# A change to a kernel

A Trainium2 kernel in raw Bass. Each change is traced through the code before it is run; then its result is given, and at the end why.

## The inputs

From the reference program:

~~~python
D_MODEL = 1024
BATCH = 1
SEQ = 512
DEPTH = 2
GRID_W = 64
CTX_LEN = 256
F32 = jnp.float32
EPS = 1e-6
NEG = -1e30
N_MOD = 9
FFN_RESIDUAL = 0.5
D_FF = 256 * math.ceil(8 * D_MODEL / 3 / 256)
HEAD_DIM = 64
A_Q_HEADS = D_MODEL // (2 * HEAD_DIM)
A_KV_HEADS = max(1, A_Q_HEADS // 4)
WINDOW = 128
BLOCK = 128
ROPE_BASE = 10000.0
R_DIM = 64
R_HEADS = D_MODEL // (2 * R_DIM)
R_CHUNK = 128
R_MIN_EXP = 5.0
A_Q_W = A_Q_HEADS * HEAD_DIM
A_KV_W = A_KV_HEADS * HEAD_DIM
R_W = R_HEADS * R_DIM
Q_WIDTHS = (A_Q_W, R_W, R_W)
KV_WIDTHS = (A_KV_W, A_KV_W, R_W, R_W)
Q_SIDE = sum(Q_WIDTHS)
IN_W = Q_SIDE + sum(KV_WIDTHS)
MIX_W = A_Q_W + R_W
HY_EMB = 33
HY_ORDER = 64
HY_SHORT = 3
HY_MAX_DECAY = math.log(1e-2) / 0.3
HY_MIN_DECAY = math.log(1e-2) / 1.5
N_EVEN = (DEPTH + 1) // 2
N_ODD = DEPTH // 2
kernel_name = 'hybrid_swa_retention_hyena_prefix_dit'
_drawn_inputs = setup_inputs
def setup_inputs(seed: int = 0) -> dict:
    key = jax.random.key(seed)
    ks = iter(jax.random.split(key, 32))
    D = D_MODEL
    def nrm(shape, s):
        return jax.random.normal(next(ks), shape, F32) * s
    expo = jnp.arange(R_HEADS, dtype=F32) + R_MIN_EXP
    decay0 = jnp.log(2.0 ** expo - 1.0)
    return {
        'x': nrm((BATCH, SEQ, D), 1.0),
        'c': nrm((BATCH, D), 1.0),
        'ctx': nrm((BATCH, CTX_LEN, D), 1.0),
        'c_ctx': nrm((D,), 1.0),
        'w_mod': nrm((DEPTH, D, N_MOD * D), 0.5 * D ** -0.5),
        'b_mod': nrm((DEPTH, N_MOD * D), 0.02),
        'norm_pre': 1.0 + nrm((DEPTH, 3, D), 0.02),
        'norm_post': 1.0 + nrm((DEPTH, 3, D), 0.02),
        'ffn_gate': nrm((DEPTH, 2, D, D_FF), D ** -0.5),
        'ffn_up': nrm((DEPTH, 2, D, D_FF), D ** -0.5),
        'ffn_down': nrm((DEPTH, 2, D_FF, D), D_FF ** -0.5),
        'mix_w_in': nrm((N_EVEN, D, IN_W), D ** -0.5),
        'attn_sink': nrm((N_EVEN, A_Q_HEADS), 0.5),
        'ret_decay': decay0 + nrm((N_EVEN, 2, R_HEADS), 0.1),
        'mix_w_out': nrm((N_EVEN, MIX_W, D), MIX_W ** -0.5),
        'hy_w_in': nrm((N_ODD, D, 3 * D), D ** -0.5),
        'hy_b_in': nrm((N_ODD, 3 * D), 0.02),
        'hy_short_w': nrm((N_ODD, HY_SHORT, 3 * D), HY_SHORT ** -0.5),
        'hy_short_b': nrm((N_ODD, 3 * D), 0.02),
        'hy_f0': nrm((N_ODD, HY_EMB, HY_ORDER), HY_EMB ** -0.5),
        'hy_fb0': nrm((N_ODD, HY_ORDER), 0.1),
        'hy_f1': nrm((N_ODD, HY_ORDER, HY_ORDER), HY_ORDER ** -0.5),
        'hy_fb1': nrm((N_ODD, HY_ORDER), 0.1),
        'hy_f2': nrm((N_ODD, HY_ORDER, HY_ORDER), HY_ORDER ** -0.5),
        'hy_fb2': nrm((N_ODD, HY_ORDER), 0.1),
        'hy_f3': nrm((N_ODD, HY_ORDER, 2 * D), 0.05 * HY_ORDER ** -0.5),
        'hy_freq': 1.0 + nrm((N_ODD, HY_ORDER), 0.02),
        'hy_bias': nrm((N_ODD, D), 1.0),
        'hy_w_out': nrm((N_ODD, D, D), D ** -0.5),
    }
def setup_inputs(seed=0):
    import zlib
    import numpy as np
    out = dict(_drawn_inputs(seed))
    spreads = {}
    factors = {'norm_pre': 3.172,
     'norm_post': 5.307,
     'attn_sink': 64.0,
     'hy_b_in': 6.024,
     'hy_short_b': 5.597,
     'hy_fb0': 4.56,
     'hy_fb1': 4.791,
     'hy_fb2': 2.941,
     'hy_freq': 8.0}
    for name, (base, spread) in spreads.items():
        noise = np.random.default_rng([zlib.crc32(name.encode()), seed]).standard_normal(out[name].shape)
        drawn = base * np.exp(spread * noise) if base else spread * noise
        out[name] = jnp.asarray(drawn.astype(out[name].dtype))
    for name, factor in factors.items():
        out[name] = (out[name] * factor).astype(out[name].dtype)
    return out
~~~

## The kernel

This version passes the check below. Parts that the changes do not touch are left out, as marked.

~~~python
from contextlib import ExitStack
import math
import numpy as np
import concourse.bass as bass
from concourse import mybir
F32 = mybir.dt.float32
F32R = mybir.dt.float32r
ALU = mybir.AluOpType
ACT = mybir.ActivationFunctionType
AX = mybir.AxisListType
P = 128
D = 1024
KT = D // P
SEQ = 512
CTX = 256
ALL = SEQ + CTX
D_FF = 2816
FT = D_FF // P
HALF_TILES = (12, 10)
HEAD = 64
# ... lines 21 to 24 left out
RING = 4
BANKS = 4
IN_TILES = 22
MASK_W = 3 * P
HB = 256
POS_TILES = 8
HID = 64
# ... lines 32 to 41 left out
WITH_CTX = AK + AV + RV + RK
ROTATED = [t for t in FIRST if t in AK + AQ + RQ]
FIRST_CTX = FIRST.index(AK[0])
FIRST_SPLITS = [()] + [(n + 3,) for n in range(1, len(FIRST) - 1)] + [()]
# ... lines 46 to 51 stand in the diff
        slots += [(rows, [a], SEQ), (ctx, [a, b], CTX), (rows, [b], SEQ)]
    return slots + [("gate", [t], SEQ) for t in RG[1:]]
SLOTS = make_slots()
LAST_SLOT = {t: s for s, (_, ts, _) in enumerate(SLOTS) for t in ts}
# ... lines 56 to 58 left out
ROT_SLOTS = [s for s, (kind, _, _) in enumerate(SLOTS) if kind == "rot"]
VAL_SLOTS = [s for s, (kind, _, _) in enumerate(SLOTS) if kind in ("val", "val_ctx")]
# ... lines 61 to 91 left out
def stepped(eng, n, body, unrolled=False):
# ... lines 93 to 101 left out
    def __init__(self, src, blocks, cols, mods=None):
        self.src, self.blocks, self.cols, self.mods = src, blocks, cols, mods
        self.first = 0
        self.unrolled = False
# ... lines 106 to 108 left out
    def __init__(self, first, layer, v, steps, who=0, other=None, after=0):
        self.first, self.layer, self.v, self.steps, self.who, self.other = first, layer, v, steps, who, other or {}
        self.after = after
# ... lines 112 to 116 left out
def build(nc, io):
    stages = []
    def stage(name, src, blocks, cols, mods=None):
        s = Stage(src, blocks, cols, mods)
        s.first = stages[-1][1].first + stages[-1][1].blocks if stages else 0
        stages.append((name, s))
        return s
    ffns = []
    for which, half0, half1 in [(0, Mods(2, 0, 2, 6), Mods(8, 0, 1, 4, 1, {0: (8, 0)})), (0, None, None)]:
# ... lines 126 to 129 left out
    for s in (ffns[0][2], ffns[0][3], ffns[1][0], ffns[1][3]):
        s.unrolled = True
    mix_in = stage("mix_in", io["mix_in"], IN_TILES, 1024)
    mix_out = stage("mix_out", io["mix_out"], KT, 1024)
    for which, half0, half1 in [(1, None, Mods(12, 1, 0, 4)), (2, Mods(16, 1, 4, 5, after=1), None)]:
        ffns.append([stage("gu", io["gate_up"][which, 0:24], 24, 1024, half0),
                     stage("dn", io["down_a"][which], 16, 768),
                     stage("gu", io["gate_up"][which, 24:44], 20, 1024, half1),
                     stage("dn", io["down_b"][which], 16, 640)])
# ... lines 139 to 149 stand in the diff
    def cols_of(b):
        return next(s.cols for _, s in stages if s.first <= b < s.first + s.blocks)
    with ExitStack() as ctx:
        def sb(name, shape, dt=F32):
            return ctx.enter_context(nc.sbuf_tensor(name, shape, dt))
        def sem(name):
            return ctx.enter_context(nc.semaphore(name))
        with ExitStack() as r:
            taper = r.enter_context(nc.sbuf_tensor("taper", [P, 4, 2, 512], F32))
            pos = r.enter_context(nc.sbuf_tensor("pos", [P, 512], F32))
# ... lines 160 to 165 left out
        with ExitStack() as r:
            h_hi = r.enter_context(nc.sbuf_tensor("h_hi", [P, KT, SEQ], F32R))
# ... lines 168 to 172 left out
        with ExitStack() as r:
            w_hi = r.enter_context(nc.sbuf_tensor("w_hi", [P, RING, 1024], F32R))
        spare_hi = sb("spare_hi", [P, RING, 1024])
        with ExitStack() as r:
            w_lo = r.enter_context(nc.sbuf_tensor("w_lo", [P, RING, 1024], F32R))
# ... lines 178 to 181 left out
        gain_out = sb("gain_out", [P, 2, 3, 2, KT])
# ... lines 183 to 187 left out
        ident = sb("ident", [P, P])
        ones = sb("ones", [P, P])
        eps = sb("eps", [P, 1])
        prod = sb("prod", [P, 2, SEQ])
        square = sb("square", [P, 2, SEQ])
        sumsq = sb("sumsq", [P, SEQ])
        rms = sb("rms", [P, 4])
# ... lines 195 to 198 left out
        warm = sb("warm", [P, 1])
        fb = sb("fb", [P, 4])
        sink = sb("sink", [P, HEADS])
        ret = sb("ret", [P, 2 * HEADS])
        log_decay = sb("log_decay", [P, 2 * HEADS])
        ls = sb("ls", [P, 6, 2 * HEADS])
# ... lines 205 to 210 stand in the diff
            def __enter__(self):
                scopes.append(ExitStack())
            def __exit__(self, *_):
                scopes.pop().close()
        def rb(name, shape, dt=F32):
            return scopes[-1].enter_context(nc.sbuf_tensor(name, shape, dt))
        with region():
            cx = rb("cx", [P, KT, CTX])
# ... lines 219 to 221 left out
            act_hi = rb("act_hi", [P, 12, SEQ], F32R)
            act_lo = rb("act_lo", [P, 12, SEQ], F32R)
            silu = square
            mod_raw = rb("mod_raw", [P, RING, 1024])
            c_row = rb("c_row", [P, D])
# ... lines 227 to 232 stand in the diff
            aq = rb("aq", [P, 4, SEQ])
            rq = rb("rq", [P, 4, SEQ])
            av = rb("av", [P, ALL // P, P])
# ... lines 236 to 289 left out
        psum = ctx.enter_context(nc.psum_tensor("psum", [P, 8, 512], F32))
        DOWN_BANK, STAT, RBC, MODP, MODT = (4, 3), 4, 5, 6, 7
        SUM_W = 64
        def sums_in(bank, tiles, col=0):
# ... lines 294 to 297 left out
        hi_split, lo_split, block_done, result_read = map(sem, ("hi_split", "lo_split", "block_done", "result_read"))
        silu_ready, act_hi_ready, act_ready = map(sem, ("silu_ready", "act_hi_ready", "act_ready"))
# ... lines 300 to 306 left out
        square_ready, square_used = sem("square_ready"), sem("square_used")
        stat_ready, rms_ready, rinv_ready, wide_ready, rbc_ready = map(
            sem, ("stat_ready", "rms_ready", "rinv_ready", "wide_ready", "rbc_ready"))
        norm_ready, full_ready, h_hi_ready, h_ready, x_ready = map(
            sem, ("norm_ready", "full_ready", "h_hi_ready", "h_ready", "x_ready"))
        stored = sem("stored")
# ... lines 313 to 332 left out
        def wait_slot(eng, s):
            if s in PARTIAL:
                eng.wait_ge(part_done, PARTIAL.index(s) + 1)
            else:
                eng.wait_ge(block_done, RING + mix_in.first + ORDER.index(SLOTS[s][1][-1]) + 1)
        side_loaded, padded, dve_step = sem("side_loaded"), sem("padded"), sem("dve_step")
# ... lines 339 to 341 left out
        scores_ready, scores_read, exp_ready, probs_ready = map(sem, ("scores_ready", "scores_read", "exp_ready", "probs_ready"))
        probs_turned, probs_t_ready, pv_done = map(sem, ("probs_turned", "probs_t_ready", "pv_done"))
# ... lines 344 to 352 left out
        hid_landed, hid_sum, hid_arg, hid_ready = map(sem, ("hid_landed", "hid_sum", "hid_arg", "hid_ready"))
        hid_step = [sem("hid_step0"), sem("hid_step1")]
        f3_landed, dft_landed, taps_sum, taps_ready = map(sem, ("f3_landed", "dft_landed", "taps_sum", "taps_ready"))
        taper_landed = [sem(f"taper_landed{i}") for i in range(4)]
        part_sum, odd_ready, filt_ready = map(sem, ("part_sum", "odd_ready", "filt_ready"))
        bias_landed, bias_in = sem("bias_landed"), sem("bias_in")
        odd_part = spare_hi[:, 2:4, :].rearrange("p b (a c) -> p (b a) c", c=512)
        filt_stored = [sem(f"filt_stored{d}") for d in range(3)]
        z_ready, mid_ready, conv_done, u_t_ready = map(sem, ("z_ready", "mid_ready", "conv_done", "u_t_ready"))
        u_turned, u_ready, filt_loaded = sem("u_turned"), sem("u_ready"), [[sem(f"filt_loaded{c}{d}") for d in range(3)] for c in range(2)]
        waves_loaded = sem("waves_loaded")
# ... lines 364 to 369 stand in the diff
        def _(sp):
            sp.dma_start(pos[:], io["pos"]).then_inc(hid_landed, 16)
            sp.dma_start(hid_w[:], io["hy_f"]).then_inc(hid_landed, 16)
            sp.dma_start(fb[:], io["hy_fb"]).then_inc(hid_landed, 16)
            sp.dma_start(c_cols[:], io["c_cols"]).then_inc(c_loaded, 16)
            sp.dma_start(f3[:], io["hy_f3"]).then_inc(f3_landed, 16)
            sp.dma_start(bias_row[0:1, :], io["hy_bias"]).then_inc(bias_landed, 16)
            for q in range(PAIRS):
                if q >= 4:
                    sp.wait_ge(taps_ready, (2, 7, 8, 6)[q - 4])
                sp.dma_start(taper[:, q % 4], io["decay"][q]).then_inc(taper_landed[q % 4], 16)
                if q == 3:
                    sp.dma_start(dft_f[:], io["dft_f"]).then_inc(dft_landed, 16)
                    sp.dma_start(x[:], io["x"]).then_inc(x_loaded, 16)
            sp.dma_start(c_row[:], io["c_rows"][0]).then_inc(c_row_loaded, 16)
            def load_block(b, rel, first, src):
                slot = (first + rel) % RING
                sp.wait_ge(lo_split, b + 1)
                sp.dma_start(raw[:, slot, 0:src.shape[-1]], src).then_inc(raw_landed[slot], 16)
            def store_filter(some):
                for n in some:
                    c, d = divmod(n, 3)
                    sp.wait_ge(filt_ready, 2 * n + 2)
                    sp.dma_start(filt_dram[c][:, d], made[:, d]).then_inc(filt_stored[d], 16)
            def run_stage(s):
                first = s.first
                def step(i, last):
                    for j in range(4):
                        load_block(first + 4 * i + j, j, first, s.src[4 * i + j])
                if s.blocks % 4 == 0:
                    stepped(sp, s.blocks // 4, step)
                else:
                    for b in range(s.blocks):
                        load_block(first + b, b, first, s.src[b])
# ... lines 404 to 415 left out
            first_stage(ffns[0][0])
            for s in ffns[0][1:] + ffns[1]:
                run_stage(s)
            run_stage(mix_in)
            run_stage(mix_out)
            for ss in ffns[2:4]:
                for s in ss:
# ... lines 423 to 434 stand in the diff
            pe.sem_inc(block_done, RING)
            pe.sem_inc(mod_used, RING)
            def three(out, w, cols, hi, lo, start, stop):
                slot, c = w
                pe.matmul(out, w_hi[:, slot, c:c + P], hi, start=start, stop=False)
                pe.matmul(out, w_hi[:, slot, c:c + P], lo, start=False, stop=False)
                return pe.matmul(out, w_lo[:, slot, c:c + P], hi, start=False, stop=stop)
# ... lines 442 to 454 left out
            def hidden(layer):
                for half in range(2):
# ... lines 457 to 460 left out
                    cols = slice(HB * half, HB * half + HB)
                    pe.matmul(psum[:, half, 0:HB], hid_w[:, layer, :], hid[:, cols] if layer else pos[:, cols],
                              start=True, stop=True).then_inc(hid_sum, 1)
            def make_taps(pairs):
                pe.wait_ge(f3_landed, 16)
                pe.wait_ge(hid_ready, 6)
                for q in pairs:
# ... lines 468 to 472 left out
                    for half in range(2):
                        rows = slice(HID * half, HID * half + HID)
# ... lines 475 to 497 left out
            def quad_hi(b0, p0, h0):
                pe.wait_ge(h_hi_ready, h0 - KT + 1)
                for j in range(4):
                    out, slot = psum[:, (p0 + j) % 4, :], (b0 + j) % RING
                    pe.matmul(out, w_hi[:, slot, 0:P], h_hi[:, 0, :], start=True, stop=False)
                    pe.matmul(out, w_lo[:, slot, 0:P], h_hi[:, 0, :], start=False, stop=False)
            def gate_up(s, T, beside=lambda i: None, paired_done=lambda: None):
                b0, p0 = s.first, at["p"]
                h0 = at["h"]
                together = 4 if s.quad else 2
                def step(i, last):
                    paired = isinstance(i, int) and i == 0
                    if paired:
                        for j in range(together):
                            pe.wait_ge(lo_split, RING + b0 + j + 1)
                            pe.wait_ge(result_read, p0 + j + 1)
                        if together == 4:
                            quad_hi(b0, p0, h0)
                        for k, j in side_by_side(together):
                            if j == 0:
                                pe.wait_ge(h_ready, h0 - KT + k + 1)
                            if together == 4 and k == 0:
                                pe.matmul(psum[:, (p0 + j) % 4, 0:T], w_hi[:, (b0 + j) % RING, 0:P], h_lo[:, 0, 0:T],
                                          start=False, stop=False)
                                continue
                            ins = three(psum[:, (p0 + j) % 4, 0:T], ((b0 + j) % RING, k * P), P, h_hi[:, k, 0:T], h_lo[:, k, 0:T],
                                        k == 0, k == KT - 1)
                            if k == KT - 1:
                                ins.then_inc(block_done, 1)
                        paired_done()
                    for j in range(together if paired else 0, 4):
                        pe.wait_ge(lo_split, RING + b0 + 4 * i + j + 1)
                        pe.wait_ge(result_read, p0 + 4 * i + j + 1)
                        bank = (p0 + j) % 4
                        slot = (b0 + j) % RING
                        for k in range(KT):
                            ins = three(psum[:, bank, 0:T], (slot, k * P), P, h_hi[:, k, 0:T], h_lo[:, k, 0:T],
                                        k == 0, k == KT - 1)
                        ins.then_inc(block_done, 1)
                        if j == 2:
                            beside(i)
                stepped(pe, s.blocks // 4, step, s.unrolled)
                at["p"] += s.blocks
                at["f"] += s.blocks // 2
            def down(s, T, tiles, beside=lambda i: None, bank_of_sums=None):
# ... lines 543 to 545 left out
                def step(i, last):
                    for dd in range(2):
                        bank = DOWN_BANK[dd]
                        if dd or not isinstance(i, int) or i:
                            pe.wait_ge(result_read, BANKS + p0 + 2 * i + dd - 1)
                        for half in range(2):
                            j = 2 * dd + half
                            slot = (b0 + j) % RING
# ... lines 554 to 611 left out
            def norm_sums(T, own, bank=STAT):
# ... lines 613 to 621 left out
                for d in range(added, KT):
                    pe.wait_ge(square_ready, KT * n + d + 1)
                    stat(square[:, d % 2, :], T, d == 0, d == KT - 1, bank).then_inc(square_used, 1)
            def norm_spread(T, bank=RBC, wide=rinv_wide):
                pe.wait_ge(wide_ready, at["norm"] + 1)
# ... lines 627 to 630 left out
            def norm(T, own):
                norm_sums(T, own)
                norm_spread(T)
            def ffn(ss, T):
                at["h"] += KT
                gate_up(ss[0], T)
                down(ss[1], T, HALF_TILES[0])
                gate_up(ss[2], T)
                down(ss[3], T, HALF_TILES[1])
                if ss[3].following:
                    fused_norm(ss[3])
# ... lines 642 to 647 stand in the diff
                def ctx_norm(i):
                    if not isinstance(i, int):
                        return
# ... lines 651 to 654 left out
                gate_up(sx[0], SEQ, ctx_norm, lambda: pe.wait_ge(filt_ready, PARTS))
                down(sx[1], SEQ, HALF_TILES[0])
# ... lines 657 to 823 left out
                def rows(t):
                    if t == 0:
                        pe.wait_ge(roped, ALL_ROT)
                        pe.wait_ge(v_ready, ALL_VAL)
                        pe.wait_ge(part_copied, len(COPY_SLOTS))
                    else:
                        pe.wait_ge(rows_copied, t)
                    for j in range(KEY_TILES):
                        ins = pe.transpose(psum[:, BANK_ROWS + j // 4, j % 4 * P:j % 4 * P + P], rk[:, t, j * P:j * P + P], ident[:, :])
                    ins.then_inc(rows_ready, 1)
# ... lines 834 to 963 left out
            def hyena():
# ... lines 965 to 1017 left out
                for n in range(4, 24):
                    b = hy_in.first + n
                    pe.wait_ge(lo_split, RING + b + 1)
                    pe.wait_ge(result_read, at["p"] + 1)
# ... lines 1022 to 1024 left out
                    ins.then_inc(block_done, 1)
# ... lines 1026 to 1035 left out
                for d in range(2):
                    pe.wait_ge(lo_split, RING + hy_out.first + d + 1)
                for k in range(KT):
                    pe.wait_ge(g_split, k + 1)
                    for d in range(2):
                        ins = three(psum[:, out_bank(d, p + d), :], ((hy_out.first + d) % RING, k * P), P, h_hi[:, k, :], h_lo[:, k, :],
                                    k == 0, k == KT - 1)
                        if k == KT - 1:
                            ins.then_inc(block_done, 1)
                at["p"] += 2
# ... lines 1046 to 1052 stand in the diff
            def split_hi(b0, i, cols):
                slot = b0 % RING
                act.wait_ge(raw_landed[slot], 16 * (i + b0 // RING + 1))
                act.wait_ge(block_done, b0 + 4 * i + 1)
                act.activation(w_hi[:, slot, 0:cols], raw[:, slot, 0:cols], ACT.Copy).then_inc(hi_split, 1)
            def ahead(s, i, rel, last):
                if last and s.first + 4 * i + rel >= total_blocks:
                    return
                cols = cols_of(s.first + 4 * i + rel) if last else s.cols
                split_hi(s.first + rel, i, cols)
            def hidden(layer):
                for half in range(2):
                    cols = slice(HB * half, HB * half + HB)
                    act.wait_ge(hid_arg, 2 * layer + half + 1)
                    act.activation(hid[:, cols], hid_arg_t[:, cols], ACT.Sin).then_inc(hid_ready, 1)
            def copy_odd(n):
# ... lines 1069 to 1071 left out
                act.activation(odd_part[:, n % 4, :], psum[:, 2 * (n % 2) + 1, :], ACT.Copy).then_inc(odd_ready, 1)
            def gate_up(s, T, beside=lambda i, j: None):
                b0, p0, f0 = s.first, at["p"], at["f"]
                def step(i, last):
                    for j in range(2):
                        if s.quad and isinstance(i, int) and i == 0:
                            ahead(s, i, 4 + j, last)
                        elif not (s is ffns[0][0] and isinstance(i, int) and (i, j) == (0, 0)):
                            ahead(s, i, 2 * j + 2, last)
                            ahead(s, i, 2 * j + 3, last)
                        bank = (p0 + 2 * j) % 4
                        act.wait_ge(block_done, RING + b0 + 4 * i + 2 * j + 1)
                        act.activation(silu[:, j, 0:T], psum[:, bank, 0:T], ACT.Silu).then_inc(silu_ready, 1)
                        act.wait_ge(result_read, BANKS + p0 + 4 * i + 2 * j + 2)
                        act.activation(act_hi[:, bass.ds(2 * i + j, 1), 0:T], prod[:, j:j + 1, 0:T],
                                       ACT.Copy).then_inc(act_hi_ready, 1)
                        beside(i, j)
                stepped(act, s.blocks // 4, step, s.unrolled)
                at["p"] += s.blocks
                at["f"] += s.blocks // 2
            def warm_root():
                act.activation(warm[:, :], eps[:, :], ACT.Sqrt)
            def gained(s, d, gain):
# ... lines 1095 to 1100 left out
                act.activation(slots[d % 2] if d else sum3, y[:, d, :], ACT.Square,
                               scale=gain[:, d:d + 1]).then_inc(gained_ready, 1)
# ... lines 1103 to 1111 left out
            def down(s, T, final, beside=lambda i, j: None, gain=None, far=False):
                n0, p0 = KT * at["norm"], at["p"]
# ... lines 1114 to 1155 left out
            def adaln_in(T, layer, i, who, hi, beside=lambda d: None):
                for d in range(KT):
                    beside(d)
                    adaln_tile(T, layer, i, who, hi, d)
                at["pre"] += 1
# ... lines 1161 to 1203 left out
            def ffn(ss, T, layer, i, who):
                adaln_in(T, layer, i, who, h_hi)
                act.activation(warm[:, :], eps[:, :], ACT.Silu)
                gate_up(ss[0], T)
                def row_again(i, dd):
                    if ss is ffns[2] and isinstance(i, int) and (i, dd) == (0, 0):
                        act.wait_ge(c_row_again, 16)
                        act.activation(c_row[:], c_row[:], ACT.Silu).then_inc(c_ready, 1)
                down(ss[1], T, False, row_again)
                gate_up(ss[2], T)
                down(ss[3], T, True, gain=gain_out[:, layer, i, who, :])
                if ss[3].following:
                    fused_norm(ss[3])
                else:
                    norm(T)
# ... lines 1219 to 1257 left out
            def split_ahead(b):
                if b + 2 < total_blocks:
                    split_hi(b + 2, 0, cols_of(b + 2))
# ... lines 1261 to 1451 left out
            def project(s, gain):
                n0, p0 = KT * at["norm"], at["p"]
# ... lines 1454 to 1471 left out
            def hyena():
# ... lines 1473 to 1488 left out
                for n in range(24):
# ... lines 1490 to 1494 left out
                    d, kind = hy_block(n)
                    col = (8, 16, 0)[kind] + d
                    act.wait_ge(block_done, RING + b + 1)
                    if n >= 2:
                        act.wait_ge(conv_done, n - 1)
                    act.activation(zp[:, n % 2, 1:SEQ + 1], psum[:, at["p"] % 4, :], ACT.Identity,
                                   bias=hy_cols[:, 0, col:col + 1]).then_inc(z_ready, 1)
# ... lines 1502 to 1508 left out
                    act.activation(dst, zp[:, n % 2, 1:SEQ + 1], ACT.Identity, bias=hy_cols[:, 4, col:col + 1],
                                   scale=hy_cols[:, 2, col:col + 1]).then_inc(mid_ready, 1)
# ... lines 1511 to 1514 left out
                act.wait_ge(block_done, RING + hy_in.first + 24)
                for d in range(KT):
                    act.wait_ge(g_ready, d + 1)
                    act.activation(h_hi[:, d, :], x0[:, d, :], ACT.Copy).then_inc(g_hi_ready, 1)
# ... lines 1519 to 1525 stand in the diff
            pending = None
            dve.memset(ones[:, :], 1.0).then_inc(zeroed, 1)
            dve.memset(eps[:, :], EPS).then_inc(zeroed, 1)
            dve.memset(c_wide[:], 0.0).then_inc(zeroed, 1)
            dve.sem_inc(lo_split, RING)
            dve.sem_inc(result_read, BANKS)
            def split_lo(b0, i, cols):
                slot = b0 % RING
                dve.wait_ge(hi_split, b0 + 4 * i + 1)
                ins = dve.tensor_tensor(w_lo[:, slot, 0:cols], raw[:, slot, 0:cols], w_hi[:, slot, 0:cols].bitcast(F32),
                                        ALU.subtract)
                ins.then_inc(lo_split, 1)
            def ahead(s, i, rel, last):
                if last and s.first + 4 * i + rel >= total_blocks:
                    return
                cols = cols_of(s.first + 4 * i + rel) if last else s.cols
# ... lines 1542 to 1545 left out
            def mod_finish(g, layer, v):
                dve.wait_ge(mod_turned, g + 1)
                turned = psum[:, MODT, 0:256].rearrange("p (h j c) -> p c j h", h=2, j=4)
                for who in range(2):
                    dst = mod[:, layer, bass.ds(v, 1), who, :].rearrange("p o (j h) -> p (o j) h", h=2)
                    bias = b_mod[:, layer, bass.ds(v, 1), :].rearrange("p o (j h) -> p (o j) h", h=2)
                    ins = dve.tensor_tensor(dst, turned[:, who], bias, ALU.add)
                ins.then_inc(mod_ready, 1)
            def mod_add(g, who, ks):
                row = c_ctx_row if who else c_row[:]
                if who:
                    dve.wait_ge(c_ready, 3)
                for k in ks:
# ... lines 1559 to 1562 left out
                    dve.scalar_tensor_tensor(src, src, 1.0, row, ALU.mult, ALU.mult,
                                             accum_out=mod_cols[:, k:k + 1]).then_inc(mod_used, 1)
# ... lines 1565 to 1616 left out
            def gain_post(layer, i, w):
                dve.wait_ge(mod_ready, MODS_FOR[layer, i, GATE])
                for who in range(2 if (layer, i) < (0, 1) else 1):
                    ins = dve.scalar_tensor_tensor(gain_out[:, layer, i, who, :], mod[:, layer, 3 * i + GATE, who, :], w,
                                                   g_post[:, layer, i, :], ALU.mult, ALU.mult)
                ins.then_inc(dve_step, 1)
# ... lines 1623 to 1652 left out
            def gate_up(s, T, beside=lambda i, j: None):
                nonlocal pending
                b0, p0, f0 = s.first, at["p"], at["f"]
                def step(i, last):
                    for j in range(2):
                        if s.quad and isinstance(i, int) and i == 0:
                            ahead(s, i, 4 + j, last)
                        elif not (s is ffns[0][0] and isinstance(i, int) and (i, j) == (0, 0)):
                            ahead(s, i, 2 * j + 2, last)
                            ahead(s, i, 2 * j + 3, last)
                        bank = (p0 + 2 * j + 1) % 4
                        dve.wait_ge(block_done, RING + b0 + 4 * i + 2 * j + 2)
                        dve.wait_ge(silu_ready, f0 + 2 * i + j + 1)
                        ins = dve.tensor_tensor(prod[:, j, 0:T], psum[:, bank, 0:T], silu[:, j, 0:T], ALU.mult)
                        ins.then_inc(result_read, 2)
                        dve.wait_ge(act_hi_ready, f0 + 2 * i + j + 1)
                        dve.wait_ge(result_read, BANKS + p0 + 4 * i + 2 * j + 2)
                        fl = bass.ds(2 * i + j, 1)
                        dve.tensor_tensor(act_lo[:, fl, 0:T], prod[:, j:j + 1, 0:T], act_hi[:, fl, 0:T].bitcast(F32),
                                          ALU.subtract).then_inc(act_ready, 1)
                        mods_of(s, i, j)
                        beside(i, j)
                stepped(dve, s.blocks // 4, step, s.unrolled)
                at["p"] += s.blocks
                at["f"] += s.blocks // 2
                pending = s.mods if s.mods and s.mods.after + s.mods.steps == s.blocks // 4 else None
# ... lines 1679 to 1796 left out
            def adaln_in(src, T, hi, lo, rinv_all=None, beside=lambda d: None):
                if rinv_all is None:
                    rinv_all = psum[:, RBC, 0:T]
                for d in range(KT + 1):
                    beside(d)
                    adaln_tile(src, T, hi, lo, rinv_all, d)
                at["pre"] += 1
# ... lines 1804 to 1841 left out
            def ffn(ss, T, layer, i, who, src, pre=None):
                gate_up(ss[0], T)
                down(ss[1], T, False)
                if ss is ffns[2]:
                    dve.wait_ge(c_ready, 4)
                gate_up(ss[2], T)
                if pre:
                    gains((layer, i, 0.5), None)
                    gain = gain_out[:, layer, i, who, :]
                    down(ss[3], T, True, gain=gain, middle=lambda: gains(None, pre))
                    fused_norm(ss[3], gain, *pre)
                    return
                down(ss[3], T, True)
                norm(T)
                gain_post(layer, i, 0.5)
                at["step"] += 1
                dve.wait_ge(dve_step, at["step"])
                adaln_out(src, T, layer, i, who)
# ... lines 1860 to 1923 left out
            def seq(ins):
                ins.then_inc(dve_step, 1)
                at["step"] += 1
                dve.wait_ge(dve_step, at["step"])
# ... lines 1928 to 1973 left out
            def split_ahead(b):
                if b + 2 < total_blocks:
                    split_lo(b + 2, 0, cols_of(b + 2))
# ... lines 1977 to 2218 left out
                def finish(t):
                    if t == 0:
                        dve.wait_ge(gate_ready, 2)
                    dve.wait_ge(ospread_ready, t + 1)
                    seq(dve.tensor_tensor(prod[:, 0, :], prod[:, 0, :], psum[:, BANK_NORM, :], ALU.mult))
                    dve.tensor_tensor(full[:, 0, :], prod[:, 0, :], silu_g[:, t, :], ALU.mult).then_inc(oval_ready, 1)
# ... lines 2225 to 2289 left out
            def hyena():
# ... lines 2291 to 2361 left out
                for n in range(24):
# ... lines 2363 to 2370 left out
                    d, kind = hy_block(n)
# ... lines 2372 to 2374 left out
                    dve.scalar_tensor_tensor(dst, zp[:, n % 2, 0:SEQ], hy_cols[:, 1, col:col + 1], dst, ALU.mult, ALU.add).then_inc(result_read, 1)
                    at["p"] += 1
                    dve.wait_ge(result_read, BANKS + at["p"])
                    dve.scalar_tensor_tensor(dst, zp[:, n % 2, 2:SEQ + 2], hy_cols[:, 3, col:col + 1], dst, ALU.mult, ALU.add).then_inc(conv_done, 1)
# ... lines 2379 to 2383 left out
                for d in range(HALF):
                    split_g(d)
                    gate(HALF + d)
                for d in range(HALF, KT):
# ... lines 2388 to 2394 stand in the diff
                for k in range(KT):
                    pool.wait_ge(mod_used, KT * g + k + 1)
                    src = io["w_rows"][layer, v, k] if rows else io["w_mod"][v, k]
                    pool.dma_start(mod_raw[:, k % RING, :], src).then_inc(mod_landed[k % RING], 16)
            def load_mods(g, layer, v0, v1, rows=True):
                with pool.Fori(v0, v1) as v:
                    load_mod(g - v0 + v, layer, v, rows)
            def swap(r0, r1):
                for r in range(r0, r1):
# ... lines 2404 to 2406 left out
                    for part in range(4):
                        dst, src = slice(32 * part, 32 * part + 32), slice(32 * (part ^ 1), 32 * (part ^ 1) + 32)
                        pool.dma_start(square[dst, r % 2, :], full[src, r % 2, :]).then_inc(swap_landed[r % 2], 16)
# ... lines 2410 to 2415 left out
            pool.wait_ge(block_done, RING + mix_in.first)
# ... lines 2417 to 2454 left out
def constants():
    t = {}
    t["ident"] = np.eye(P, dtype=np.float32)
    half = HEAD // 2
    grid_w = 64
    pos = np.arange(SEQ)
    row, col = (pos // grid_w).astype(np.float32), (pos % grid_w).astype(np.float32)
# ... lines 2462 to 2481 left out
    at = np.abs(lag)
# ... lines 2483 to 2488 left out
    order = np.arange(2 * SEQ).reshape(4, P, 2).transpose(0, 2, 1).reshape(2, SEQ)
    emb = np.concatenate([tt[None], np.cos(fw), -np.sin(fw)], 0).astype(np.float32)
    t["pos"] = np.zeros((P, SEQ), np.float32)
    for half in range(2):
# ... lines 2493 to 2510 left out
def tiles(w):
# ... lines 2512 to 2515 left out
def layout(inp):
# ... lines 2517 to 2528 left out
    for l in range(2):
        for j in range(2):
            pair = np.stack([tiles(a["ffn_gate"][l, j]), tiles(a["ffn_up"][l, j])], 1)
            gu.append(pair.reshape(2 * FT, P, D))
            down = a["ffn_down"][l, j].reshape(FT, P, KT, P).transpose(2, 1, 0, 3)
            n = HALF_TILES[0]
# ... lines 2535 to 2540 stand in the diff
    o["hy_out"] = tiles(a["hy_w_out"][0])
    o["sink"] = np.broadcast_to(a["attn_sink"][0][None], (P, HEADS))
    o["ret"] = np.broadcast_to(a["ret_decay"][0].reshape(1, 2 * HEADS), (P, 2 * HEADS))
# ... lines 2544 to 2546 left out
    o["hy_bias"] = a["hy_bias"][0].reshape(1, D)
    o["hy_f"] = np.zeros((P, 3, P), np.float32)
    for half in range(2):
        at = HID * half
        for n, f in enumerate((a["hy_f0"][0], a["hy_f1"][0], a["hy_f2"][0])):
            o["hy_f"][at:at + f.shape[0], n, at:at + HID] = f
    o["hy_f3"] = np.concatenate([a["hy_f3"][0][:, D:], a["hy_f3"][0][:, :D]], 0)
    o["hy_fb"] = np.tile(np.stack([a["hy_fb0"][0], a["hy_fb1"][0], a["hy_fb2"][0], a["hy_freq"][0]], -1), (2, 1))
    o.update(constants())
    return {k: np.ascontiguousarray(v) for k, v in o.items()}
def kernel(**inputs):
    import concourse.bacc as bacc
    from concourse.bass_utils import run_bass_kernel_spmd
    nc = bacc.Bacc("TRN2", target_bir_lowering=False, num_devices=1)
# ... lines 2561 to 2568 stand in the diff
~~~

## The check

Each version is built for the chip and then run in the instruction-level simulator with its race detector on. The run must end, and the outputs must be finite and agree with the reference within bounds. A version can fail by a data race, a semaphore race, a deadlock, NaN or inf, wrong values, a read of memory that it has not written, or a refusal by the build. The simulator fills memory that was never written with NaN and refuses most reads of bytes that still belong to an earlier tile. The race detector takes semaphore waits and drains, with what follows from them, as order. Queue order serves between TensorE's matmuls and transposes, except in the row-tile case below; on another engine it does not order a compute instruction's write after an earlier compute instruction's read, whatever the distance. It also counts as data races, when nothing orders them, two engines on one PSUM bank and 32-partition quadrant, reads included; two matmuls from different row tiles of one tiling mode into one bank and quadrant; and two Pool instructions in which different Q7 cores both read or both write the same 16 partitions, the cores being counted from each operand's start partition. A wait on an engine's compute instruction covers its earlier compute instructions. Most reads of SBUF or PSUM bytes last written under another tensor's name are refused, padding included.

## Change 1, to the kernel above

~~~diff
--- before.py
+++ after.py
@@ -46,6 +46,8 @@
 KEY_TILES = ALL // P
 PAIRS_QK = HEADS // 2 * (SEQ // P)
 CHUNKS = SEQ // P
+TOKENS = SEQ // P
+LAST_GROUP = 4
 def make_slots():
     slots = [("rot", [t], SEQ) for t in RQ[3:]]
     for (a, b), rows, ctx in ((RK[0:2], "rot", "keys"), (RK[2:4], "rot", "keys"), (RV[0:2], "val", "val_ctx"), (RV[2:4], "val", "val_ctx")):
@@ -139,11 +141,11 @@
     hy_in = stage("hy_in", io["hy_in"], 24, 1024)
     hy_out = stage("hy_out", io["hy_out"], KT, 1024)
     ffns.append([stage("gu", io["gate_up"][3, 0:24], 24, 1024),
-                 stage("dn", io["down_a"][3], 16, 768),
+                 stage("dn", io["down_rows"][0:12], 12, 1024),
                  stage("gu", io["gate_up"][3, 24:44], 20, 1024),
-                 stage("dn", io["down_b"][3], 16, 640)])
+                 stage("dn", io["down_rows"][12:22], 10, 1024)])
     total_blocks = stages[-1][1].first + stages[-1][1].blocks
-    ffns[3][0].unrolled = True
+    ffns[3][0].unrolled = ffns[4][0].unrolled = True
     for s, following in ((mix_out, ffns[2][0]), (ffns[2][3], ffns[3][0]), (ffns[3][3], hy_in), (hy_out, ffns[4][0])):
         s.following, following.quad = following, True
         s.unrolled = True
@@ -205,6 +207,7 @@
         stats = sb("stats", [P, 2, 8])
         small = sb("small", [P, 6, 4])
         kept_ms, rms2, rinv2 = small[:, 0, :], small[:, 1, :], small[:, 2, :]
+        gain_dram = nc.dram_tensor("gain_dram", (KT, P), F32).ap()
         filt_dram = nc.dram_tensor("filt_dram", (2, P, 3, 4, 512), F32).ap()
         scopes = []
         class region:
@@ -227,6 +230,8 @@
             kept_ctx = rb("kept_ctx", [P, CTX])
             mod_row = kept_ctx
             kept_rinv = y[:, 0:2, CTX:SEQ]
+            y_rows = y[:].rearrange("p (t a) c -> p t (a c)", t=TOKENS)
+            gain_row = cx[:, 0:4, :].rearrange("p a c -> p (a c)")
         with region():
             rv = rb("rv", [P, ALL // P, 512])
             rk = rb("rk", [P, 4, ALL])
@@ -364,6 +369,13 @@
         uf_sum, uf_ready, product_step, yf_ready = map(sem, ("uf_sum", "uf_ready", "product_step", "yf_ready"))
         back_ready, g_ready, g_hi_ready, g_split = map(sem, ("back_ready", "g_ready", "g_hi_ready", "g_split"))
         osq_ready, osum_ready, orms_ready, oval_ready = map(sem, ("osq_ready", "osum_ready", "orms_ready", "oval_ready"))
+        x_turned, x_rows_ready, row_summed, y_rows_ready = map(sem, ("x_turned", "x_rows_ready", "row_summed", "y_rows_ready"))
+        row_root, out_ready, last_gain, gain_out_there, gain_row_loaded = map(
+            sem, ("row_root", "out_ready", "last_gain", "gain_out_there", "gain_row_loaded"))
+        row_sums, row_rinv = small[:, 3, :], small[:, 4, :]
+        x_rows = [x[:, :, t * P:t * P + P] for t in range(TOKENS)]
+        def rows_bank(t, half, first):
+            return 2 * t + half if first else (2 * t + half + 4) % 8
         LOADS = 6
         block = ctx.enter_context(nc.Block())
         @block.sync
@@ -423,12 +435,17 @@
                     run_stage(s)
             run_stage(hy_in)
             run_stage(hy_out)
-            for s in ffns[4]:
+            run_stage(ffns[4][0])
+            sp.wait_ge(last_gain, 1)
+            sp.dma_start(gain_dram.rearrange("k p -> p k"), gain_out[:, 1, 2, 0, :], allow_slow_non_contiguous=True).then_inc(gain_out_there, 16)
+            sp.wait_ge(gain_out_there, 16)
+            sp.dma_start(gain_row, gain_dram.rearrange("(o k) p -> o (k p)", o=1).to_broadcast([P, D])).then_inc(gain_row_loaded, 16)
+            for s in ffns[4][1:]:
                 run_stage(s)
-            for d in range(KT):
-                sp.wait_ge(x_ready, 48 + d + 1)
-                sp.dma_start(io["out"][:, d], x[:, d, :]).then_inc(stored, 16)
-            sp.wait_ge(stored, 16 * KT)
+            for t in range(TOKENS):
+                sp.wait_ge(out_ready, t + 1)
+                sp.dma_start(io["out"][t], y_rows[:, t, :]).then_inc(stored, 16)
+            sp.wait_ge(stored, 16 * TOKENS)
         @block.tensor
         def _(pe):
             at = {"p": 0, "f": 0, "norm": 0, "h": 0, "fused": 0}
@@ -642,6 +659,52 @@
                 else:
                     keep_busy(5)
                     norm(T, 1)
+            def down_rows(s, tiles, first):
+                b0, p0, f0 = s.first, at["p"], at["f"] - tiles
+                group = tiles if first else tiles - LAST_GROUP
+                order = [2, 3, 0, 1] if first else range(TOKENS)
+                def row(t, half, f):
+                    slot = (b0 + f) % RING
+                    bank, cols, width = rows_bank(t, half, first), slice(t * P, t * P + P), slice(half * SEQ, half * SEQ + SEQ)
+                    pe.matmul(psum[:, bank, :], act_hi[:, f, cols], w_hi[:, slot, width], start=(f == 0), stop=False)
+                    pe.matmul(psum[:, bank, :], act_lo[:, f, cols], w_hi[:, slot, width], start=False, stop=False)
+                    return pe.matmul(psum[:, bank, :], act_hi[:, f, cols], w_lo[:, slot, width], start=False, stop=(f == tiles - 1))
+                for f in range(group):
+                    pe.wait_ge(lo_split, RING + b0 + f + 1)
+                    pe.wait_ge(act_ready, f0 + f + 1)
+                    last = f == tiles - 1
+                    for t in range(TOKENS) if last else order:
+                        for half in range(2):
+                            if f == 0 and rows_bank(t, half, first) < BANKS:
+                                pe.wait_ge(result_read, p0 + rows_bank(t, half, first) + 1)
+                            ins = row(t, half, f)
+                            if last:
+                                ins.then_inc(row_summed, 1)
+                    pe.sem_inc(block_done, 1) if last else ins.then_inc(block_done, 1)
+                for t in range(0 if first else TOKENS):
+                    for half in range(2):
+                        for f in range(group, tiles):
+                            if (t, half) == (0, 0):
+                                pe.wait_ge(lo_split, RING + b0 + f + 1)
+                                pe.wait_ge(act_ready, f0 + f + 1)
+                            ins = row(t, half, f)
+                            if (t, half) == (TOKENS - 1, 1) and f < tiles - 1:
+                                ins.then_inc(block_done, 1)
+                        ins.then_inc(row_summed, 1)
+                at["p"] += KT
+            def turn_x(i):
+                for d in (2 * i - 2, 2 * i - 1) if 1 <= i <= KT // 2 else ():
+                    if i > 1:
+                        pe.wait_ge(x_rows_ready, d - 1)
+                    for t in range(TOKENS):
+                        ins = pe.transpose(psum[:, BANKS + d % 2, t * P:t * P + P], x[:, d, t * P:t * P + P], ident[:, :])
+                    ins.then_inc(x_turned, 1)
+            def last_ffn(ss):
+                at["h"] += KT
+                gate_up(ss[0], SEQ, turn_x)
+                down_rows(ss[1], HALF_TILES[0], True)
+                gate_up(ss[2], SEQ)
+                down_rows(ss[3], HALF_TILES[1], False)
             def first_ffns():
                 sx, sc = ffns[0:2]
                 at["h"] += KT
@@ -1046,7 +1109,7 @@
             hyena()
             project(hy_out, 2)
             fused_norm(hy_out)
-            ffn(ffns[4], SEQ)
+            last_ffn(ffns[4])
         @block.scalar
         def _(act):
             at = {"p": 0, "f": 0, "norm": 0, "xr": 0, "pre": 0, "stat": 0, "fused": 0}
@@ -1519,7 +1582,33 @@
             hyena()
             project(hy_out, gain_out[:, 1, 1, 0, :])
             fused_norm(hy_out)
-            ffn(ffns[4], SEQ, 1, 2, 0)
+            def down_rows(s, tiles):
+                for f in range(tiles):
+                    split_ahead(s.first + f)
+                at["p"] += KT
+            def last_ffn(ss):
+                def keep_x(i, j):
+                    if j == 1 and 1 <= i <= KT // 2:
+                        for d in (2 * i - 2, 2 * i - 1):
+                            act.wait_ge(x_turned, d + 1)
+                            act.activation(x[:, d, :], psum[:, BANKS + d % 2, :], ACT.Copy).then_inc(x_rows_ready, 1)
+                adaln_in(SEQ, 1, 2, 0, h_hi)
+                act.activation(warm[:, :], eps[:, :], ACT.Silu)
+                gate_up(ss[0], SEQ, keep_x)
+                down_rows(ss[1], HALF_TILES[0])
+                gate_up(ss[2], SEQ)
+                down_rows(ss[3], HALF_TILES[1])
+                warm_root()
+                for t in range(TOKENS):
+                    act.wait_ge(y_rows_ready, 2 * t + 2)
+                    if t:
+                        act.wait_ge(row_root, t)
+                    act.activation(square[:].rearrange("p a c -> p (a c)"), y_rows[:, t, :], ACT.Square,
+                                   accum_out=row_sums[:, t:t + 1]).then_inc(square_ready, 1)
+                    act.wait_ge(square_ready, KT * at["norm"] + t + 1)
+                    act.activation(rms[:, t:t + 1], row_sums[:, t:t + 1], ACT.Sqrt, bias=eps[:, 0:1],
+                                   scale=1.0 / D).then_inc(row_root, 1)
+            last_ffn(ffns[4])
         @block.vector
         def _(dve):
             at = {"p": 0, "f": 0, "norm": 0, "xr": 0, "pre": 0, "step": 0, "z": 3, "fused": 0}
@@ -2388,7 +2477,47 @@
                     split_g(d)
             hyena()
             mixer_out(hy_out, 1)
-            ffn(ffns[4], SEQ, 1, 2, 0, x)
+            def down_rows(s, tiles, finish):
+                b0 = s.first
+                for f in range(tiles):
+                    split_ahead(b0 + f)
+                for t in range(TOKENS):
+                    for half in range(2):
+                        finish(t, half)
+                at["p"] += KT
+            def last_ffn(ss):
+                def keep(t, half):
+                    dve.wait_ge(row_summed, 2 * t + half + 1)
+                    dve.tensor_copy(y_rows[:, t, half * SEQ:half * SEQ + SEQ], psum[:, rows_bank(t, half, True), :]).then_inc(result_read, 1)
+                def finish(t, half):
+                    out = y_rows[:, t, half * SEQ:half * SEQ + SEQ]
+                    dve.wait_ge(row_summed, KT + 2 * t + half + 1)
+                    dve.tensor_tensor(out, psum[:, rows_bank(t, half, False), :], out, ALU.add).then_inc(y_rows_ready, 1)
+                    if half == 0:
+                        return
+                    scaled = prod[:].rearrange("p a c -> p (a c)")
+                    if t == 0:
+                        dve.wait_ge(gain_row_loaded, 16)
+                        dve.wait_ge(x_rows_ready, KT)
+                    else:
+                        dve.wait_ge(out_ready, t)
+                    dve.wait_ge(y_rows_ready, 2 * t + 2)
+                    dve.tensor_tensor(scaled, y_rows[:, t, :], gain_row, ALU.mult).then_inc(dve_step, 1)
+                    at["step"] += 1
+                    dve.wait_ge(row_root, t + 1)
+                    seq(dve.reciprocal(row_rinv[:, t:t + 1], rms[:, t:t + 1]))
+                    rows = lambda v: v.rearrange("p (d c) -> p d c", d=KT)
+                    dve.scalar_tensor_tensor(rows(y_rows[:, t, :]), rows(scaled), row_rinv[:, t:t + 1], x_rows[t],
+                                             ALU.mult, ALU.add).then_inc(out_ready, 1)
+                gain_post(1, 2, 0.5)
+                at["step"] += 1
+                dve.wait_ge(dve_step, at["step"])
+                dve.sem_inc(last_gain, 1)
+                gate_up(ss[0], SEQ)
+                down_rows(ss[1], HALF_TILES[0], keep)
+                gate_up(ss[2], SEQ)
+                down_rows(ss[3], HALF_TILES[1], finish)
+            last_ffn(ffns[4])
         @block.gpsimd
         def _(pool):
             def load_mod(g, layer, v, rows=True):
@@ -2535,6 +2664,7 @@
             for out, part, per in ((da, down[:, :, :n], n // 2), (db, down[:, :, n:], (FT - n) // 2)):
                 out.append(part.reshape(KT, P, 2, per, P).transpose(0, 2, 1, 3, 4).reshape(2 * KT, P, per * P))
     o["gate_up"], o["down_a"], o["down_b"] = np.stack(gu), np.stack(da), np.stack(db)
+    o["down_rows"] = a["ffn_down"][1, 1].reshape(FT, P, D)
     o["mix_in"] = tiles(a["mix_w_in"][0])[ORDER]
     o["mix_out"] = tiles(a["mix_w_out"][0])
     o["hy_in"] = tiles(a["hy_w_in"][0])[[t * KT + d for d, t in ((d, (1, 2, 0)[kind]) for d, kind in map(hy_block, range(24)))]]
@@ -2561,8 +2691,8 @@
     arrays = layout(inputs)
     io = {k: nc.dram_tensor(f"in_{k}", v.shape, mybir.dt.from_np(v.dtype), kind="ExternalInput").ap()
           for k, v in arrays.items()}
-    io["out"] = nc.dram_tensor("out", (P, KT, SEQ), F32, kind="ExternalOutput").ap()
+    io["out"] = nc.dram_tensor("out", (TOKENS, P, D), F32, kind="ExternalOutput").ap()
     build(nc, io)
     r = run_bass_kernel_spmd(nc, [{f"in_{k}": v for k, v in arrays.items()}], core_ids=[0])
     got = r.results[0]["out"]
-    return np.ascontiguousarray(got.transpose(2, 1, 0).reshape(1, SEQ, D))
+    return np.ascontiguousarray(got.reshape(1, SEQ, D))
~~~

### Trace

1. The hunks in order.
- Constants `TOKENS` = 4 and `LAST_GROUP` = 4.
- `ffns[4]` down stages become 12 and 10 blocks of 1024 columns, and `ffns[4][0]` is unrolled.
- New DRAM `gain_dram` (8, 128). Views `y_rows` (of `y`) and `gain_row` (of `cx`).
- New semaphores, `row_sums` and `row_rinv` in `small`, `x_rows`, and `rows_bank` over all eight banks.
- SP: gain round trip and output by token tile.
- PE: `down_rows`, `turn_x`, `last_ffn`. ACT: `keep_x`, split loops, row squares and roots. DVE: `keep`, `finish`, `last_gain`.
- Host: `down_rows` weights, output (4, 128, 1024).

2. Layout. `ffn_down[1,1].reshape(FT,P,D)` gives block f the hidden rows 128f+p. The matmul uses `act_hi[:, f, cols]` (128 columns) as stationary and `w_hi[:, slot, width]` (512 columns) as moving, so the output has tokens on partitions and 512 fp32, one bank. Three products hi·hi, lo·hi, hi·lo match `three`. The output [t,p,D] reshapes to [1,512,1024]. This is right.

3. Block counts. With 24 blocks in `ss[0]`, the last step splits rel 4 and 5, blocks 24 and 25, which are blocks 0 and 1 of `ss[1]`. `split_ahead` for f = 0..11 splits f+2, ending with blocks 0 and 1 of `ss[2]`. `ss[2]` ends the same way, and `ss[3]` stops at `b + 2 < total_blocks`. All widths are 1024. SP's 12 blocks run in three steps and its 10 by the plain loop. No gap or repeat.

4. Does `turn_x` collide with `keep_x`? For i=1, d=0 and 1 write banks 4 and 5. At i=2, d=2 waits `x_rows_ready` 1 and d=3 waits 2. At i=4, d=7 waits 6. Each is the earlier ACT read of the same bank. Before i=1, STAT and RBC were read for the norm, and PE has waited for every `h_ready`. ACT's d=2i-2 wait needs PE's j==2 point of the same step, which needs only ACT's previous step. No cycle. `isinstance` tests are unaffected since the stage is unrolled.

5. Is `x` final when PE reads it, and free when ACT writes it? By i=1 PE has passed a `result_read` wait met by DVE gate work queued after the fused norm, which covers DVE's earlier x writes and reads. ACT overwrites `x[:, d, :]` only after `x_turned` d+1. After the transposes, `x[:, d, tP:tP+P]` holds token tP+p, feature 128d+c, as `x_rows[t]` expects.

6. First `down_rows`: banks 4 to 7 have no explicit wait. Is bank 4 still being read by ACT (d=6)? PE first waits `lo_split` of `ss[1]` block 0. Its `hi_split` comes from ACT in step (5,1), after `keep_x(4,1)` on ACT. A wait on an engine's compute instruction covers its earlier compute instructions, so banks 4 and 5 are free. Banks 6 and 7 were last used in the norm chain that `h_ready` closes.

7. Banks 0 to 3 wait `result_read` p0+bank+1. That fits if p0 is a multiple of 4: the result p0-4+bank then lies in that bank and its read brings the count to p0+bank+1. Printed slots beyond the first group are 1+12+3 = 16. The first group's slots and some counts in the mixer and hyena are left out, so the residue cannot be formed here; every other printed stage adds a multiple of 4.

8. `keep` adds 8 to `result_read`. The next `gate_up` waits p0+9 for its first block, so five copies are done, bank 0 among them; block 3 waits p0+12, so all eight are done. The second `down_rows` thus finds banks 4 to 7 free, and 0 to 3 wait as before. Its order t=0..3 uses banks 4,5,6,7,0,1,2,3, once each.

9. Deadlock in the second? `group` = 6. Block 9's split needs block 5 done, which is signalled in the group loop. f=6..9 are all awaited at (0,0), and RING 4 holds exactly these. DVE splits all ten before `finish`, and no split needs `finish`. It runs.

10. Does `pe.sem_inc(block_done, 1)` for f=11 signal too early? The reader it frees is `split_hi` of `ss[2]` block 3, which overwrites the slot of `ss[1]` block 11. ACT reaches it in `ahead` rel 3 before any wait on a later matmul. The order rests on the increment alone. The Trainium skill (PSUM page) says a sequencer-only increment can fire once earlier matmuls are dispatched, not completed. On the chip this is weak. The check, however, takes TensorE queue order between TensorE instructions and lets a wait on an engine's instruction cover earlier ones. By that rule the increment follows the matmuls, and its place after f=10's increment is kept. Whether the builder's `sem_inc` counts as such an instruction is not printed; this stays open as the main risk.

11. Gain path. `gain_post` is followed by a wait on `dve_step`, then `last_gain`. SP stores 128×8 elements, waits 16, then loads a broadcast row of (k p), feature order 128k+p. `cx` is in the same region family as `y`, and the later tensors over it have been consumed before DVE's `last_gain`. DVE waits `gain_row_loaded` 16. The written name and read name are both `cx`.

12. Tail, t=0: `y_rows_ready` reaches 2. ACT squares into `square`, whose silu readers finished before that. It waits `square_ready` KT·norm+1, takes the root, and increments `row_root`. DVE writes `prod` (its last ACT reader was awaited by `act_hi_ready`), waits `row_root` 1, and takes the reciprocal with `seq`, whose wait also covers the `prod` write. It then writes `y_rows[:,0]`, which ACT has read. For t=1 `out_ready` 1 guards `prod`, and `row_root` 1 guards `square`. For t=3 the same with 3. SP stores after `out_ready` t+1 and waits 64.

13. Operands. DVE adds read one PSUM input and write SBUF, and the last op has both tensor inputs at partition 0. `act_hi` rewrites in `ss[2]` follow `block_done` of its block 0, which lies behind all row matmuls. Both are legal and ordered.

14. Weighing. Values, banks and counts close. The riskiest access is ACT's `w_hi` write for `ss[2]` block 3, closed only by `pe.sem_inc(block_done, 1)` under the check's queue-order rule; if that rule does not reach `sem_inc`, a data race on `w_hi` comes first. The bank residue in step 7 is the second risk. The forecast is a pass, with moderate confidence.

Verdict before the run: it passes the check (chance of passing: 60 in 100).

### Result

The version failed with a semaphore race.

~~~text
SemaphoreRace: PE (I-11571) increments semaphore 106:block_done from 405 to 406 and is not ordered after Activation (I-15014)'s wait for it >= 403, which can be met by PE (I-11492) (incremented it to 403) and also by this update: on hardware the wait may pass after either.
~~~

## Trying a fix

Step 10 names the fault. PE's I-11571 is `pe.sem_inc(block_done, 1)`, raising 405 to 406 with no wait on the matmuls, so it may precede I-11492's 403, which Activation's I-15014 awaits. The increment must follow completed row matmuls, whose last completion raises `row_summed` to `KT`.

~~~diff
--- before.py
+++ after.py
@@ -681,5 +681,9 @@
                             if last:
                                 ins.then_inc(row_summed, 1)
-                    pe.sem_inc(block_done, 1) if last else ins.then_inc(block_done, 1)
+                    if last:
+                        pe.wait_ge(row_summed, KT)
+                        pe.sem_inc(block_done, 1)
+                    else:
+                        ins.then_inc(block_done, 1)
                 for t in range(0 if first else TOKENS):
                     for half in range(2):
~~~

In the first `down_rows` the eight rows of f=11 each add one to `row_summed`, so PE's wait for `KT` is met by its own last matmul and cannot deadlock. It puts 406 after every earlier `block_done` increment and after the reads of the slot. The second call never takes this branch, and no count changes. A hidden fault may remain in the tail, in the reuse of `cx` for `gain_row`, or in the bank residue of step 7. Chance of passing: 77 in 100.

The patched version passed the check.

The run confirms that waiting for `row_summed` to reach `KT` before `pe.sem_inc(block_done, 1)` clears the race, and that the forecast's reuse of `cx` and the bank residue hid no fault the check sees; the patched version was not run on a chip. It cures the fault: the increment now follows completion. It gives up one overlap, since PE issues no matmul of `ss[2]` until f=11's have completed. The change stays whole.

## Why change 1 failed

The rule is on the Trainium skill's PSUM page: an increment attached to a matmul fires at completion, while a sequencer-only one needs only earlier dispatch. The printed `gate_up` attaches its `block_done` increments to matmuls, and so likely does the partly left-out `down` that served this stage before.

A chip could be harmed (not run): f=11's matmuls may still read their slot when `split_hi` of block 405 overwrites `w_hi` there. The initial `pe.sem_inc(block_done, RING)` precedes all of PE's matmuls.

The trace in hindsight. Step 10 found the right line and the right skill rule, then set the rule aside: "By that rule the increment follows the matmuls, and its place after f=10's increment is kept." Queue order between TensorE instructions does not make a sequencer increment wait for their completion. The step left the matter open, although the page it cited settles it.

It also tested only ACT's wait for block 405. Listing ACT's waits for blocks 402 to 405 against PE's last `lo_split` wait, which reaches only the split of block 401, would have shown that none of the four is known to be past when the increment fires; nor is the increment ordered after the matmul completions that they count. Step 14 then named a data race on `w_hi`, where the check reported a semaphore race.

Step 4 was also false in saying that PE's j==2 point "needs only ACT's previous step": block 4i+2 is split by `ahead(s, i, 2 * j + 2, last)` at j=0 of the same step. There is still no cycle, because `keep_x` waits only at j=1, after that split.

Step 11 closed the reuse of `cx` by assertion, without quoting a line, and step 7 left the bank residue unresolved. The patched version keeps both places unchanged and passed.

To carry over. When a change puts a bare `sem_inc` on PE into a semaphore otherwise raised by matmul completions, check for every wait at a lower count that the increment is ordered after the wait, or after the increments that the wait counts. A wait that counts the bare increment itself needs it ordered after the reads that it reports as done. Treat the increment as showing dispatch only, even after the last matmul, unless a wait or a drain first puts it after that matmul's completion.
